# A change to a kernel

A Trainium2 kernel in Tile. Each change is traced through the code before it is run; then its result is given, and at the end why.

## The inputs

From the reference program:

~~~python
D_MODEL = 1024
BATCH = 1
SEQ = 1024
DEPTH = 1
GDN_HEADS = 4
GDN_HEAD_DIM = 128
GDN_WIDTH = GDN_HEADS * GDN_HEAD_DIM
GDN_CONV = 4
GDN_CHUNK = 64
DIL_HEADS = 8
DIL_HEAD_DIM = 64
DIL_WIDTH = DIL_HEADS * DIL_HEAD_DIM
DIL_PATTERNS = ((128, 1), (512, 4), (2048, 16))
BAND_BLOCK = 128
MIX_WIDTH = GDN_WIDTH + DIL_WIDTH
IN_COLS = 3 * GDN_WIDTH + GDN_WIDTH + 2 * GDN_HEADS + 3 * DIL_WIDTH
D_FF = 2816
FFN_CONV = 3
EPS = 1e-6
kernel_name = "hymba_gdn_dilated_convffn"
_drawn_inputs = setup_inputs
def setup_inputs(seed: int = 0) -> dict:
    key = jax.random.key(seed)
    ks = jax.random.split(key, 14)
    f32 = jnp.float32
    x = jax.random.normal(ks[0], (BATCH, SEQ, D_MODEL), f32)
    norm1_w = 1.0 + 0.02 * jax.random.normal(ks[1], (DEPTH, D_MODEL), f32)
    w_in = jax.random.normal(ks[2], (DEPTH, D_MODEL, IN_COLS), f32) * D_MODEL ** -0.5
    conv_qkv_w = jax.random.normal(ks[3], (DEPTH, GDN_CONV, 3 * GDN_WIDTH), f32) * GDN_CONV ** -0.5
    a_log = jnp.log(jax.random.uniform(ks[4], (DEPTH, GDN_HEADS), f32, 1.0, 16.0))
    dt = jnp.exp(jax.random.uniform(ks[5], (DEPTH, GDN_HEADS), f32, math.log(1e-3), math.log(1e-1)))
    dt_bias = dt + jnp.log(-jnp.expm1(-dt))
    gdn_norm_w = 1.0 + 0.02 * jax.random.normal(ks[6], (DEPTH, GDN_HEAD_DIM), f32)
    w_out = jax.random.normal(ks[7], (DEPTH, MIX_WIDTH, D_MODEL), f32) * MIX_WIDTH ** -0.5
    norm2_w = 1.0 + 0.02 * jax.random.normal(ks[8], (DEPTH, D_MODEL), f32)
    w_up = jax.random.normal(ks[9], (DEPTH, D_MODEL, 2 * D_FF), f32) * D_MODEL ** -0.5
    ffn_conv_w = jax.random.normal(ks[10], (DEPTH, FFN_CONV, 2 * D_FF), f32) * FFN_CONV ** -0.5
    w_down = jax.random.normal(ks[11], (DEPTH, D_FF, D_MODEL), f32) * D_FF ** -0.5
    final_norm_w = 1.0 + 0.02 * jax.random.normal(ks[12], (D_MODEL,), f32)
    return {"x": x, "norm1_w": norm1_w, "w_in": w_in, "conv_qkv_w": conv_qkv_w,
            "a_log": a_log, "dt_bias": dt_bias, "gdn_norm_w": gdn_norm_w, "w_out": w_out,
            "norm2_w": norm2_w, "w_up": w_up, "ffn_conv_w": ffn_conv_w, "w_down": w_down,
            "final_norm_w": final_norm_w}
def setup_inputs(seed=0):
    import zlib
    import numpy as np
    out = dict(_drawn_inputs(seed))
    spreads = {}
    factors = {'norm1_w': 3.633, 'gdn_norm_w': 6.476, 'norm2_w': 12.03, 'final_norm_w': 8.342}
    for name, (base, spread) in spreads.items():
        noise = np.random.default_rng([zlib.crc32(name.encode()), seed]).standard_normal(out[name].shape)
        drawn = base * np.exp(spread * noise) if base else spread * noise
        out[name] = __import__('jax').numpy.asarray(drawn.astype(out[name].dtype))
    for name, factor in factors.items():
        out[name] = (out[name] * factor).astype(out[name].dtype)
    return out
~~~

## The kernel

This version passes the check below. Parts that the changes do not touch are left out, as marked.

~~~python
import numpy as np
from contextlib import ExitStack
import concourse.bass as bass
import concourse.tile as tile
from concourse import mybir
F32 = mybir.dt.float32
F32R = mybir.dt.float32r
AF = mybir.ActivationFunctionType
OP = mybir.AluOpType
AX = mybir.AxisListType
PSUM = bass.MemoryType.PSUM
DRAM = bass.MemoryType.DRAM
P = 128
S = 1024
KT = 8
H = 4
NCH = 8
FT = 22
NEG = -1.0e30
APART = 0.5
KSLACK = 1.0
EPS = 1e-6
SLOTS = {"kT": 2, "kU": 2, "dv": 2, "dw": 2, "kt": 4, "uy": 5, "qa": 4, "ev": 2, "go": 2, "Xa": 7, "Xb": 9}
TURNS = {"kT*": ("kT", "kU"), "dv*": ("dv", "dw"), "X": ("Xa",) * 7 + ("Xb",) * 9}
HTAGS = ("kU", "kU", "dw", "dw", "kt", "kt", "kt", "kt", "uy", "uy", "uy", "uy", "uy", "qa", "qa", "qa", "qa",
         "ev", "ev", "go", "go") + ("Xa",) * 7
R1TAGS = ("kU", "kt", "qa", "uy", "kt", "qa", "uy", "ev", "kU", "dw", "uy")
R2TAGS = ("kt", "kt", "uy", "uy", "qa", "qa", "ev", "go", "go", "dw", "Xa")
PTAGS = ("Xb",) * 9 + ("Xa",) * 2
TOKEN = "pe"
SLACK = 3.0
HOP = 0.5
ASLACK = 1.2
MSLACK = 1.5
PSLACK = 0.5
TSLACK = -1.0, -0.6
URGENT = 400
MGAP = 0.6
DENSE = ([("k", 3), ("V", 0), ("V", 1)] + [(c, h) for h in range(4) for c in "qv"]
         + [("a", p, i) for p in range(4) for i in range(2)] + [("z", h) for h in range(4)])
class Weave:
    def __init__(self):
        self.pe = 0.0
        self.free = {}
        self.ready = {}
        self.made = {}
        self.used = {}
        self.rings = {}
        self.streams = []
        self.done = set()
    def add(self, level, gen):
        self.streams.append([self.pe, level, len(self.streams), gen])
    def slot(self, tile, tag, bufs):
        ring = self.rings.setdefault(tag, [])
        name = tile.tensor.name
        self.ready[name] = self.used.get(ring[-bufs], 0.0) if len(ring) >= bufs else 0.0
        ring.append(name)
        return tile
    def slot_free(self, tag, bufs):
        ring = self.rings.get(tag, [])
        return self.used.get(ring[-bufs], 0.0) - self.pe if len(ring) >= bufs else 0.0
    def account(self, engine, us, outs, ins, lag):
        names = [a.tensor.name for a in outs + ins]
        free = max(self.free.get(engine, 0.0), self.pe)
        t = max([free] + [d.get(n, 0.0) for n in names for d in (self.ready, self.made)]) + us
        self.free[engine] = free + us
        for n in names:
            self.used[n] = max(self.used.get(n, 0.0), t + lag)
        for a in outs:
            self.ready[a.tensor.name] = t + lag
    def product(self, us, out, *ins):
        names = [a.tensor.name for a in ins] + [out.tensor.name]
        self.pe = max([self.pe] + [self.ready.get(n, 0.0) for n in names]) + us
        for n in names:
            self.used[n] = max(self.used.get(n, 0.0), self.pe + 0.25)
        self.made[out.tensor.name] = self.pe + 0.25
    def need(self, *tiles, slack=0.0):
        return max([0.0] + [self.ready.get(t.tensor.name, 0.0) for t in tiles]) - self.pe + slack
    def until(self, name):
        while name not in self.done:
            yield 0.3
    def run(self):
        idle = 0
        while self.streams:
            ready = [s for s in self.streams if s[0] <= self.pe]
            if not ready:
                self.pe = min(s[0] for s in self.streams)
                idle += 1
                assert idle < 4000, [(s[3].__name__, s[0]) for s in self.streams]
                continue
            s = min(ready, key=lambda s: s[1:3])
            before = self.pe
            try:
# ... lines 94 to 98 left out
class Engine:
    def __init__(self, wv, eng, name, fixed, per, lag=0.28, first=None):
        self.args = wv, eng, name, fixed, per, lag, first
    def __getattr__(self, op):
        wv, eng, name, fixed, per, lag, first = self.args
        def call(*a, **kw):
            aps = [x for x in a + tuple(kw.values()) if hasattr(x, "tensor")]
            acc = [kw["accum_out"]] if "accum_out" in kw else []
            n = float(np.prod(aps[0].shape[1:]))
            us = 0.3 + 0.165 * n if kw.get("op") == OP.pow else fixed + per * n
            if "func" not in kw and acc and name == "scalar" and a[2] == AF.Square:
                us += 0.15
            wv.account(name, us, aps[:1] + acc, aps[1:], lag)
            if first is None:
                return getattr(eng, op)(*a, **kw)
            with first(offset=URGENT):
                return getattr(eng, op)(*a, **kw)
        return call
def hybrid_layer(tc, I, out):
# ... lines 118 to 126 left out
    cp = es.enter_context(tc.tile_pool(name="cp", bufs=1))
    wp = es.enter_context(tc.tile_pool(name="wp", bufs=1))
    lp = es.enter_context(tc.tile_pool(name="lp", bufs=1))
    sp = es.enter_context(tc.tile_pool(name="sp", bufs=1))
    pp_ = es.enter_context(tc.tile_pool(name="pp", bufs=2, space=PSUM))
    dp = es.enter_context(tc.tile_pool(name="dp", bufs=1, space=DRAM))
    def tile_(pool, shape, dt, name, tag, bufs):
        return wv.slot(pool.tile(list(shape), dt, name=name, tag=tag, bufs=bufs), tag, bufs)
    turns = {}
    def A(name, tag, dt=F32, shape=(P, 1024)):
        if tag in TURNS:
            i = turns[tag] = turns.get(tag, -1) + 1
            tag = TURNS[tag][i % len(TURNS[tag])]
        return tile_(lp, shape, dt, name, tag, SLOTS[tag])
    def X(name, dt=F32R):
        return A(name, "X", dt)
    def const(name, shape, src=None):
        t = cp.tile(list(shape), F32, name=name)
        if src is not None:
            sy.dma_start(t, src)
        return t
    order = mybir.DependencyInfo(mybir.DependencyClass.NoSync, mybir.DependencyReason.DATA)
    def after(inst, anchor, reason="keeps a slot free until it is needed"):
        tc.add_manual_dep(inst.ins, anchor.ins.name, order, reason=reason)
    def mm(dst, lhs, rhs, us, start=True, stop=True, **kw):
        tc.stamp_issue_order_token(nc.tensor.matmul(dst, lhs, rhs, start=start, stop=stop, **kw).ins, TOKEN)
        wv.product(us, dst, lhs, rhs)
    def tp(dst, src):
        tc.stamp_issue_order_token(nc.tensor.transpose(dst, src, ident).ins, TOKEN)
        wv.product(0.11, dst, src)
    def mm3(dst, lhs, rhs, first, last, **kw):
        us = 0.2135 * rhs[0].shape[-1] / 512
        mm(dst, lhs[0], rhs[0], us, first, False, **kw)
        mm(dst, lhs[0], rhs[1], us, False, False, **kw)
        mm(dst, lhs[1], rhs[0], us, False, last, **kw)
    def split(src, hi, lo):
        ac.activation(hi, src, AF.Copy)
        return ve.tensor_tensor(lo, src, hi.bitcast(F32), op=OP.subtract)
    def raw_weight(src, n=1024):
        st = tile_(wp, [P, n], F32, "wst", "wst", 2)
        sy.dma_start(st, src)
        return st
    def weight(src, n=1024, st=None):
        if st is None:
            st = raw_weight(src, n)
        hi = tile_(wp, [P, n], F32R, "whi", "whi", 2)
        lo = tile_(wp, [P, n], F32R, "wlo", "wlo", 2)
        split(st, hi, lo)
        return hi, lo
    def wk(src, st=None):
        return [t.rearrange("p (k m) -> p k m", k=KT) for t in weight(src, st=st)]
# ... lines 178 to 182 left out
    def rsqrt(dst, src, n):
        po_.tensor_tensor(dst, src, mhalf[:, :n], op=OP.pow)
    mixer = dp.tile([8, P, S], F32, name="mixer")
    mdram = dp.tile([H, 32, 1024], F32, name="mdram")
    gdram = dp.tile([NCH * H, P], F32, name="gdram")
    xdram = dp.tile([H, 32, 1024], F32, name="xdram")
    xtdram = dp.tile([H, 32, 1024], F32, name="xtdram")
    apark = dp.tile([4, 2, P, S], F32, name="apark")
    vpark = dp.tile([S, 512], F32, name="vpark")
    qpark = dp.tile([H, P, S], F32, name="qpark")
    atpark = dp.tile([H, P, S], F32, name="atpark")
    xpark = dp.tile([KT, P, S], F32, name="xpark")
    upark = dp.tile([FT, P, S], F32, name="upark")
    def bank(tag, name="ps"):
        return tile_(pp_, (P, 512), F32, name, tag, 2)
    def next_bank(tag, *tiles, slack=0.0):
        while max(wv.need(*tiles), wv.slot_free(tag, 2)) + slack > 1e-3:
            yield max(wv.need(*tiles), wv.slot_free(tag, 2)) + slack
        return bank(tag)
    def half(i):
        return slice(i * 512, i * 512 + 512)
    def v8(t):
        return t.rearrange("p (c t) -> p c t", c=NCH)
    warm = tile_(sp, [P, P], F32, "warm", "r1", 1)
    ve.memset(warm, 1.0)
    xs, xts = [], []
    acc = A("acc", "go")
    wk0 = []
    def split_x(xt, k, sl):
        hi, lo = xs[k]
        ac.activation(hi[:, sl], xt[:, sl], AF.Copy, scale=n1[:, k:k + 1])
        ve.scalar_tensor_tensor(lo[:, sl], xt[:, sl], n1[:, k:k + 1], hi[:, sl].bitcast(F32), op0=OP.mult,
                                op1=OP.subtract)
    for k in range(KT):
        xt = A("xt", ("kT*", "dv*")[k % 2])
        xts.append(xt)
        if k % 2 == 0:
            wst = tile_(wp, [P, 2, 384], F32, "wst", "wst", 2)
            whi, wlo = [A(nm, "uy", F32R, (P, 2, 384)) if k < 4 else A(nm, "kt", F32R, (P, 2, 384))
                        for nm in ("whi", "wlo")]
            wk0.append((whi, wlo))
        xs.append((X("xhi"), X("xlo")))
        if k == 0:
            sy.dma_start(wst[:, 0, :], I["w0"][0, :, 0])
# ... lines 227 to 233 left out
        else:
# ... lines 235 to 239 left out
            split_x(xt, k, slice(0, S))
        sq = A("sq", "qa")
        ac.activation(sq, xt, AF.Square)
        if k == 0:
# ... lines 244 to 267 left out
    ve.tensor_tensor(wba[:, :, :8], wba[:, :, :8], n1[:, :, None].to_broadcast([P, KT, 8]), op=OP.mult)
    barow = A("barow", "go")
    wbank = bank("atr", "warm")
    for _ in range(18):
        mm(wbank[:, :P], warm, warm, 0.3)
    pst = [bank(t) for t in ("hf", "asc", "ch") for _ in range(2)]
    def first():
        for k in range(KT):
            w = wk0[k // 2]
            for i in range(6) if k else (0, 2, 4, 1, 3, 5):
                yield wv.need(*xs[k], *w)
                m, h = divmod(i, 2)
                wm = [t[:, k % 2, m * P:(m + 1) * P] for t in w]
                mm3(pst[i], wm, [t[:, half(h)] for t in xs[k]], k == 0, k == KT - 1)
        wv.done.add("first")
# ... lines 283 to 285 left out
        yield wv.need(acc, slack=8.0)
# ... lines 287 to 304 left out
    beta = sp.tile([P, NCH, H], F32, name="beta")
    gc = sp.tile([P, NCH, H], F32, name="gc")
    ngam = sp.tile([P, NCH, H], F32, name="ngam")
    ngc = sp.tile([P, NCH, H], F32, name="ngc")
    def gates():
# ... lines 310 to 317 left out
        yield wv.need(barow, slack=2.0)
        pt = yield from next_bank("atr", barow)
# ... lines 320 to 324 left out
        ba = sp.tile([P, NCH, 8], F32, name="ba")
# ... lines 326 to 330 left out
        zt = sp.tile([P, NCH, H], F32, name="zt")
        ve.tensor_tensor(zt, ba[:, :, H:], dtb[:, None, :].to_broadcast([P, NCH, H]), op=OP.add)
        az = sp.tile([P, NCH, H], F32, name="az")
# ... lines 334 to 337 left out
        ea = sp.tile([P, H], F32, name="ea")
        ac.activation(ea, alog, AF.Exp)
        g = sp.tile([P, NCH, H], F32, name="g")
        ve.scalar_tensor_tensor(g, az, -1.0, ea[:, None, :].to_broadcast([P, NCH, H]), op0=OP.mult,
                                       op1=OP.mult)
        pt = yield from next_bank("atr", g)
# ... lines 344 to 353 left out
        wv.done.add("gates")
    def scaled(pair, name, by_class=False, tag="ev", t=None, hs=(0, 1)):
        if t is None:
            t = A(name, tag)
        for h in hs:
            sl = half(h)
            if by_class:
                ve.tensor_tensor(t[:, sl].rearrange("p (n c u) -> p n u c", n=4, c=4),
                                        pair[h].rearrange("p (n u c) -> p n u c", n=4, c=4),
                                        rstdB[:, sl].rearrange("p (n u c) -> p n u c", n=4, c=4), op=OP.mult)
            else:
                ve.tensor_tensor(t[:, sl], pair[h], rstdB[:, sl], op=OP.mult)
        return t
    klast = []
    kends = {}
    def conv_silu(xr, j, name, tag):
        y = A(name, tag)
        ac.activation(y, xr, AF.Copy, scale=gcw[:, j, 3:4])
        for d in (1, 2, 3):
            inst = ve.scalar_tensor_tensor(y[:, d:], xr[:, :S - d], gcw[:, j, 3 - d:4 - d], y[:, d:],
                                           op0=OP.mult, op1=OP.add)
            if j // 4 == 1 and d == 2 and klast:
                after(inst, klast[-1], "the keys before go first")
        if j // 4 != 1:
            ac.activation(y, y, AF.Silu)
            return y
        th = ac.activation(xr, y, AF.Tanh, scale=0.5)
        klast.append(ve.scalar_tensor_tensor(y, xr, 1.0, y, op0=OP.add, op1=OP.mult))
        kends[j - 4] = th, klast[-1]
        return y
    def silu2(xr, name):
        y = A(name, "ev")
        ac.activation(y, xr, AF.Tanh, scale=0.5)
        ve.scalar_tensor_tensor(y, y, 1.0, xr, op0=OP.add, op1=OP.mult)
        return y
    def small(name, bufs=2):
        return tile_(sp, (P, NCH), F32, name, name, bufs)
    G = [dict() for _ in range(H)]
    T = {}
    gated = {}
    def first_keys():
        xr = [scaled(pst[2 * h:2 * h + 2], "xr", tag=("ev", "ev", "qa")[h]) for h in range(3)]
        for h in range(3):
            T["k", h] = conv_silu(xr[h], 4 + h, "kT", "kT*")
            wv.add(3, kprep(h))
            yield wv.need(T["k", h])
    def dense():
# ... lines 401 to 403 left out
        srcs, tiles = [], 0
        for col in DENSE:
            if col[0] == "V":
                srcs += [I["wv"][j] for j in range(4)]
            else:
                srcs.append(I["wi"][tiles])
                tiles += 1
        place = [0]
        raw = [raw_weight(srcs[0])]
        nxt = [weight(None, st=raw.pop())]
        raw.append(raw_weight(srcs[1]))
        def take():
            w = nxt.pop()
            i = place[0] = place[0] + 1
            if i < len(srcs):
                nxt.append(weight(None, st=raw.pop()))
            if i + 1 < len(srcs):
                raw.append(raw_weight(srcs[i + 1]))
            return w
        def values_by_token(g):
# ... lines 424 to 432 left out
            for i in range(0, 4, 2):
                vx = A("vx", "ev", shape=(P, 2, 512))
                for e in range(2):
                    c = 4 * g + i + e
# ... lines 437 to 440 left out
        for i, col in enumerate(DENSE):
# ... lines 442 to 449 left out
            for hh in range(2):
                pt = bank("hf")
                yield wv.need(pt, *w)
                for k in range(KT):
                    mm3(pt, [t[:, k, :] for t in w], [t[:, half(hh)] for t in xs[k]], k == 0, k == KT - 1)
                    yield 0.0
                pair.append(pt)
                if hh == 0:
                    xr = A("aqkv" if kind == "a" else "xr", "go" if kind == "k" else "ev")
                scaled(pair, "xr", kind == "a", t=xr, hs=(hh,))
            if kind == "k":
                T["k", h] = conv_silu(xr, 4 + h, "kT", "kT*")
                wv.add(3, kprep(h))
            elif kind == "q":
                q = conv_silu(xr, h, "qT", "qa")
                wv.add(4, qprep(h, q))
            elif kind == "v":
                v = conv_silu(xr, 8 + h, "vT", "qa")
                wv.add(4, vprep(h, v))
            elif kind == "z":
                og = gated[h] = A("og", "kT*")
                sy.dma_start(og, mixer[h])
                ve.tensor_tensor(og, og, silu2(xr, "zz"), op=OP.mult)
# ... lines 473 to 476 left out
    def tokens(src, dst, scale=None, ss=None):
        for hh in range(2):
            pt = yield from next_bank("atr", src)
            for c in range(4):
                i = 4 * hh + c
                tp(pt[:, c * P:(c + 1) * P], src[:, i * P:(i + 1) * P])
            if dst is not None and scale is None:
                ua.activation(dst[:, half(hh)], pt, AF.Copy)
            for c in range(4):
                i = 4 * hh + c
                if scale is not None:
                    ua.activation(dst[:, i * P:(i + 1) * P], pt[:, c * P:(c + 1) * P], AF.Copy,
                                         scale=scale[:, i:i + 1])
                if ss is not None:
                    sq = tile_(sp, [P, P], F32, "sq", ("osq", "w2", "w3")[i % 3], 1)
                    ua.activation(sq, pt[:, c * P:(c + 1) * P], AF.Square, accum_out=ss[:, i:i + 1])
        return dst
    def kprep(h):
        d = G[h]
        kT = T["k", h]
        yield from wv.until("gates")
        yield wv.need(gc)
        dec = A("dec", ("dv", "dw")[h % 2])
        gend = small("gend")
        gel = small("gel")
# ... lines 502 to 514 left out
        ac.activation(ge, gel, AF.Exp)
        yield wv.need(kT, slack=SLACK + 1.5 * (h == 0))
        ssk = small("ssk")
        d["ktok"] = yield from tokens(kT, A("ktok", "kt"), None, ssk)
        ve.tensor_scalar(ssk, ssk, 4.0 * EPS, None, op0=OP.add)
        nk = small("nk", 4)
# ... lines 521 to 525 left out
        ve.tensor_tensor(ke, bp, eg, op=OP.mult)
        um = A("um", "uy", shape=(P, NCH, P))
        for c0 in range(0, NCH, 4):
            pt = yield from next_bank("atr", slack=KSLACK * (c0 == h == 0))
            for c in range(4):
                cs = slice((c0 + c) * P, (c0 + c + 1) * P)
                mm(pt[:, c * P:(c + 1) * P], kT[:, cs], kT[:, cs], 0.215)
            for c in range(4):
                i = c0 + c
# ... lines 535 to 537 left out
        for r in range(4):
            b = slice(32 * r, 32 * r + 32)
            sy.dma_start(md[r], um[b, :, b])
        d.update(kT=kT, dec=dec, ge=ge, nk=nk, bp=bp, ke=ke, um=um)
        wv.done.add(("k", h))
        if all(("k", i) in wv.done for i in range(H)):
            forward_sub()
    def qprep(h, qT):
        d = G[h]
        yield from wv.until(("k", h))
        yield wv.need(qT, slack=SLACK)
# ... lines 549 to 552 left out
        rsqrt(rq, ssq, NCH)
        at = A("at", "qa", shape=(P, NCH, P))
        for c0 in range(0, NCH, 4):
            pt = yield from next_bank("atr")
            for c in range(4):
                cs = slice((c0 + c) * P, (c0 + c + 1) * P)
                mm(pt[:, c * P:(c + 1) * P], d["kT"][:, cs], qT[:, cs], 0.215)
            for c in range(4):
                i = c0 + c
# ... lines 562 to 569 left out
    def vprep(h, vT):
        yield from wv.until(("q", h))
        yield wv.need(vT, slack=SLACK)
        G[h]["vtok"] = yield from tokens(vT, A("vtok", ("dv", "dw")[h % 2]), G[h]["nk"])
        wv.done.add(("v", h))
    def forward_sub():
        mt_t = A("mt", "go")
        sy.dma_start(mt_t, mdram.rearrange("h p f -> (h p) f"))
        mt = mt_t.rearrange("p (j i) -> p j i", j=32)
        xi_t = A("xi", "go")
        xi = xi_t.rearrange("p (i c) -> p i c", i=32)
        tmp = tile_(sp, [P, 256], F32, "tmp", "t1", 1)
# ... lines 582 to 598 left out
    def apart():
        while wv.pe < mlast[0] + MGAP:
            yield mlast[0] + MGAP - wv.pe
    def merge(pair, anchor):
# ... lines 603 to 605 left out
        yts = [G[h].pop("um") for h in hs2]
        x64 = A("x64", "go", shape=(P, 2, NCH, 64))
        after(po_.memset(x64, 0.0), anchor)
        xd = xdram[2 * pair:2 * pair + 2].rearrange("h (c r) (i j) -> r i (h c) j", r=4, i=32)
# ... lines 610 to 625 left out
                for a, b in halves:
                    mm(w1v[b, e, c, :], yts[e][a, c, b], x64[a, e, c, 0:32], 0.03)
            mlast[0] = wv.pe
        for b, op in ((halves[0][1], True), (halves[1][1], False)):
            if op:
                ac.activation(w1[b], w1v[b], AF.Copy)
            else:
                ve.tensor_copy(w1[b], w1v[b])
        y1p = bank(tag)
        yield wv.need(y1p, w1, slack=MSLACK)
        y1v = y1p.rearrange("p (h c j) -> p h c j", h=2, c=NCH)
        for e in range(2):
            yield from apart()
            for c in range(NCH):
                for a, b in halves:
                    mm(y1v[a, e, c, :], w1[b, e, c, :], yts[e][b, c, b], 0.03)
                b = halves[0][1]
                mm(y1v[b, e, c, :], yts[e][b, c, b], w1[b, e, c, :], 0.03)
            mlast[0] = wv.pe
        for a, b in halves:
            for e in range(2):
                ac.activation(yts[e][a, :, b], y1v[a, e], AF.Copy, scale=-1.0)
        ve.tensor_scalar(x64[32:64, :, :, 0:32], y1v[32:64], -1.0, None, op0=OP.mult)
        lo, up = slice(0, 64), slice(64, 128)
        w2p = [bank(tag) for _ in range(2)]
        yield wv.need(*w2p, x64, *yts, slack=MSLACK)
        w2 = []
        for e in range(2):
            yield from apart()
            w2v = w2p[e].rearrange("p (c j) -> p c j", c=NCH)
            for c in range(NCH):
                mm(w2v[up, c, :], yts[e][lo, c, up], x64[lo, e, c, :], 0.11)
            mlast[0] = wv.pe
            w2.append(tile_(sp, [P, NCH, 64], F32, "w2", "t2", 2))
            if e == 0:
                ac.activation(w2[e][up], w2v[up], AF.Copy)
            else:
                ve.tensor_copy(w2[e][up], w2v[up])
        for e in range(2):
            y2p = bank(tag)
            yield wv.need(y2p, w2[e], slack=MSLACK)
            yield from apart()
            y2v = y2p.rearrange("p (c j) -> p c j", c=NCH)
            for c in range(NCH):
                mm(y2v[lo, c, :], w2[e][up, c, :], yts[e][up, c, up], 0.11)
            mlast[0] = wv.pe
            if e == 0:
                ac.activation(yts[e][lo, :, up], y2v[lo], AF.Copy, scale=-1.0)
            else:
                ve.tensor_scalar(yts[e][lo, :, up], y2v[lo], -1.0, None, op0=OP.mult)
            G[hs2[e]]["yt"] = yts[e]
            wv.done.add(("m", hs2[e]))
    def chain_load(h, s):
        t = A("qat", "go" if s == 1 and h < 2 else "qa", shape=(P, 2, 512))
        sy.dma_start(t[:, 0, :], qpark[h][:, half(s)])
        sy.dma_start(t[:, 1, :], atpark[h][:, half(s)])
        return t
    ct = []
    def chain(h):
        for i in range(H):
            yield from wv.until(("m", i))
            yield from wv.until(("v", i))
        d = G[h]
        kT, ktok, vtok, yt, ge, rq, gq, ke = [d[n] for n in ("kT", "ktok", "vtok", "yt", "ge", "rq", "gq", "ke")]
        if not ct:
            ct.append(A("ct", "uy", shape=(P, 8, P)))
        sts = ct[0][:, 2 * h:2 * h + 2, :]
        qa = chain_load(h, 0)
        ps = bank(("asc", "ch")[h // 2])
        ms = small("ms", 4)
        tg = str(h)
        st = None
        for c in range(NCH):
            cs = slice(c * P, (c + 1) * P)
            if c == 2 and h < 2:
                qb = chain_load(h, 1)
            if c == 3 and h >= 2:
                yield from wv.until(("c", h - 2, 3))
                qb = chain_load(h, 1)
            if c == 4:
                qa = qb
            qT, at = [qa[:, i, (c % 4) * P:(c % 4 + 1) * P] for i in range(2)]
            if c == 0:
                r = vtok[:, cs]
                yield wv.need(ps, vtok, yt)
            else:
                yield wv.need(ps, st, slack=HOP)
                mm(ps[:, 0:P], kT[:, cs], st, 0.215)
                r = tile_(sp, [P, P], F32, "r", "r" + tg, 1)
                uv.scalar_tensor_tensor(r, ps[:, 0:P], ngam[:, c, h:h + 1], vtok[:, cs], op0=OP.mult, op1=OP.add)
                yield wv.need(r, slack=HOP)
            mm(ps[:, P:2 * P], yt[:, c, :], r, 0.215)
            w = tile_(sp, [P, P], F32, "w", "w" + tg, 1)
            if c < NCH - 1:
                wke = tile_(sp, [P, P], F32, "wke", "r" + tg, 1)
                uv.tensor_scalar(wke, ps[:, P:2 * P], ke[:, c:c + 1], None, op0=OP.mult)
            ua.activation(w, ps[:, P:2 * P], AF.Copy)
            if c < NCH - 1:
                yield wv.need(wke, slack=HOP)
                mm(ps[:, 2 * P:3 * P], ktok[:, cs], wke, 0.215)
                sn = sts[:, c % 2, :]
                if c == 0:
                    uv.tensor_copy(sn, ps[:, 2 * P:3 * P])
                else:
                    uv.scalar_tensor_tensor(sn, st, ge[:, c:c + 1], ps[:, 2 * P:3 * P], op0=OP.mult, op1=OP.add)
            yield wv.need(w, qa, slack=HOP)
            po = yield from next_bank("atr")
            if c:
                mm(po[:, P:2 * P], qT, st, 0.215)
            mm(po[:, :P], at, w, 0.215)
            ua.activation(vtok[:, cs], po[:, :P], AF.Copy, scale=rq[:, c:c + 1])
            if c:
                uv.scalar_tensor_tensor(vtok[:, cs], po[:, P:2 * P], gq[:, c:c + 1], vtok[:, cs], op0=OP.mult,
                                        op1=OP.add)
            if c < NCH - 1:
                st = sn
            osq = tile_(sp, [P, P], F32, "osq", "osq", 1)
            ua.activation(osq, vtok[:, cs], AF.Square, accum_out=ms[:, c:c + 1])
            wv.done.add(("c", h, c))
        ve.tensor_scalar(ms, ms, 1.0 / 128, EPS, op0=OP.mult, op1=OP.add)
        rsqrt(ms, ms, NCH)
        po_.tensor_tensor(v8(vtok), v8(vtok), ms[:, :, None].to_broadcast([P, NCH, P]), op=OP.mult)
        wv.add(1, finish(h, vtok))
    def finish(h, osb):
        for hh in range(2):
            pt = yield from next_bank("atr", osb)
            for c in range(4):
                i = 4 * hh + c
                tp(pt[:, c * P:(c + 1) * P], osb[:, i * P:(i + 1) * P])
            ot = tile_(sp, [P, 512], F32, "ot", "t2", 2)
            ac.activation(ot, pt, AF.Copy, scale=gw2)
            sy.dma_start(mixer[h][:, half(hh)], ot)
        wv.done.add(("o", h))
    def by_block(t):
        return t.rearrange("p (n c u) -> p n c u", n=NCH, c=4)
    def att_load(pi):
        qT, kT = [A(nm, "uy") for nm in ("qT", "kT")]
        for i, t in enumerate((qT, kT)):
            sy.dma_start(t, apark[pi, i])
        vn, vc = A("vn", "kt"), A("vc", "kt")
        cols = slice(pi * P, (pi + 1) * P)
        by_class = vpark.rearrange("(n u c) d -> c u n d", n=NCH, c=4)
        for c in range(4):
            sy.dma_start(v8(vn)[32 * c:32 * c + 32], by_class[c][:, :, cols])
        rows = vpark.rearrange("(b p c) d -> b p c d", b=2, c=4)
        for b in range(2):
            sy.dma_start(vc.rearrange("p (b c d) -> p b c d", b=2, c=4)[:, b], rows[b][:, :, cols])
        return qT, kT, vn, vc
    HALVES = (slice(0, 64), slice(64, 128))
    def attention():
        for h in range(2):
            yield from wv.until(("c", h, NCH - 1))
        mk = A("mk", "go", shape=(P, 448))
        sy.dma_start(mk, I["mk"])
        for h in range(H):
            yield from wv.until(("o", h))
        for g in range(2):
            yield from wv.until(("V", g))
        yield from wv.until(("a", 0, 1))
        cur = att_load(0)
        def scores(pair):
            for it, tag in zip(pair, ("asc", "atr")):
                n = it["n"]
                it["k0"] = max(n - 1, 0) * P
                it["near"] = (n + 1) * P - it["k0"]
                it["far"] = max(n - 1, 0) * 32
                it["wd"] = it["far"] + it["near"]
                it["ps"] = [bank(tag) for _ in range(2)]
            yield wv.need(*pair[0]["ps"], *pair[1]["ps"], pair[0]["q"], pair[0]["k"])
            for it in pair:
                n, k0, far, wd = it["n"], it["k0"], it["far"], it["wd"]
                for e, er in enumerate(HALVES):
                    mm(it["ps"][e][:, far:wd], it["q"][er, n * P:(n + 1) * P], it["k"][er, k0:k0 + wd - far],
                       0.00085 * (wd - far))
            for it in pair:
                n, far = it["n"], it["far"]
                for c in range(4 if far else 0):
                    o = slice(32 * c, 32 * c + 32)
                    for e, er in enumerate(HALVES):
                        mm(it["ps"][e][o, :far].rearrange("p (n u) -> p n u", u=32),
                           it["q"][er, n * P + 32 * c:n * P + 32 * c + 32], by_block(it["k"])[er, :far // 32, c, :],
                           0.00022 * far, tile_position=(64 * e, 32 * c))
                softmax(it)
        def softmax(it):
            pss, wd = it.pop("ps"), it["wd"]
            sm = it["sm"] = A("sm", "dv*", shape=(P, 2, 512))
            mx = tile_(sp, [P, 4], F32, "mx", "mx", 4)
            mn, den = mx[:, :2], mx[:, 2:]
            for e in range(2):
                uv.tensor_tensor_reduce(out=sm[:, e, :wd], in0=pss[e][:, :wd], in1=mk[:, 448 - wd:], scale=-0.125,
                                        scalar=-NEG, op0=OP.add, op1=OP.min, accum_out=mn[:, e:e + 1])
            for e in range(2):
                ua.activation(sm[:, e, :wd], sm[:, e, :wd], AF.Exp, bias=mn[:, e:e + 1], scale=-1.0,
                              accum_out=den[:, e:e + 1])
            uv.reciprocal(den, den)
            for e in range(2):
                uv.tensor_scalar(sm[:, e, :wd], sm[:, e, :wd], den[:, e:e + 1], None, op0=OP.mult)
        def turn(pair):
            pts = A("pt", "dv*", shape=(P, 4, 256))
            for b, (it, tag) in enumerate(zip(pair, ("asc", "atr"))):
                sm, near, far = it["sm"], it["near"], it["far"]
                nf = -(-far // P)
                it["pt"] = []
                for e in range(2):
                    pt = pts[:, 2 * b + e, :]
                    it["pt"].append(pt)
                    pp = bank(tag)
                    yield wv.need(pp, sm, slack=TSLACK[b])
                    for i in range(near // P):
                        tp(pp[:, i * P:(i + 1) * P], sm[:, e, far + i * P:far + (i + 1) * P])
                    for i in range(nf):
                        tp(pp[:, near + i * P:near + (i + 1) * P], sm[:, e, i * P:(i + 1) * P])
                    uv.tensor_copy(pt[:, :near], pp[:, :near])
                    for i in range(nf):
                        rows = min(far - i * P, P)
                        ua.activation(it["pb"][e][:rows, it["u"], i, :], pp[:rows, near + i * P:near + (i + 1) * P],
                                      AF.Copy)
        def values(pair):
            yield wv.need(pair[0]["po"], *pair[0]["pt"], slack=-PSLACK)
            for it in pair:
                u = it["u"]
                for i in range(it["near"] // P):
                    for e, er in enumerate(HALVES):
                        mm(it["po"][er, u * P:(u + 1) * P], v8(it["vn"])[:, it["k0"] // P + i, er],
                           it["pt"][e][:, i * P:(i + 1) * P], 0.11, u == 0 and i == 0, False, skip_group_check=True)
        def merge_classes(g):
            vcv = g["vc"].rearrange("p (b c d) -> p b c d", b=2, c=4)
            po, hh = g["po"], g["hh"]
            yield wv.need(*g["pb"], slack=-PSLACK)
            parts = (((0, 128, 0), (1, 64, 2)) if hh else ((0, 64, 2),))
            for b, rows, u in parts:
                for c in range(4):
                    for e, er in enumerate(HALVES):
                        mm(po[er].rearrange("p (u t) -> p u t", u=4)[:, u:, 32 * c:32 * c + 32],
                           vcv[:rows, b, c, er], g["pb"][e][:rows, u:, b, 32 * c:32 * c + 32], 0.11 - 0.028 * u,
                           False, c == 3 and b == hh, skip_group_check=True)
        def give(g):
            po, hh = g["po"], g["hh"]
            oT = tile_(sp, [P, 512], F32, "oT", "t2", 2)
            ve.tensor_copy(oT.rearrange("p (n u c) -> p n c u", n=4, c=4),
                           po.rearrange("p (n c u) -> p n c u", n=4, c=4))
            if g["pi"] < 3 or hh == 0:
                sy.dma_start(mixer[4 + g["pi"]][:, half(hh)], oT)
            else:
                last["oT"] = oT
            if hh == 1:
                wv.done.add(("o", 4 + g["pi"]))
        pipe = []
        def advance(pair):
            done = pipe.pop() if pipe else None
            if done is not None:
                yield from turn(done)
            if pair is not None:
                yield from scores(pair)
                pipe.append(pair)
            if done is not None:
                yield from values(done)
                if done[1]["u"] == 3:
                    yield from merge_classes(done[0]["g"])
                    give(done[0]["g"])
        for pi in range(4):
            q, k, vn, vc = cur
            for hh in range(2):
                if hh == 1 and pi < 3:
                    yield from wv.until(("a", pi + 1, 1))
                    cur = att_load(pi + 1)
                po = bank("ch")
                pb = [A("pb", "qa", shape=(P, 4, 1 + hh, P)) for _ in range(2)]
                if pi == 3 and hh == 1:
                    wv.done.add("last group")
                for t in pb:
                    for rows, b in (((slice(96, 128), 0), (slice(32, 64), 1)) if hh else ((slice(32, 64), 0),)):
                        po_.memset(t[rows, 0 if b < hh else 2, b, :], 0.0)
                g = dict(po=po, pb=pb, hh=hh, pi=pi, vc=vc)
                for u in (0, 2):
                    yield from advance([dict(n=4 * hh + i, u=i, q=q, k=k, vn=vn, po=po, pb=pb, g=g)
                                        for i in (u, u + 1)])
        yield from advance(None)
        wv.done.add("attention")
    ots = {}
    last = {}
    x1 = {}
    MORDER = (0, 4, 1, 5, 2, 6, 3, 7)
    def load_residual(m):
        x1[m] = A("x1", "kT")
        sy.dma_start(x1[m], I["xT"][m * P:(m + 1) * P, :])
    def mixer_splits():
        yield from wv.until("dense")
        load_residual(MORDER[0])
        load_residual(MORDER[1])
        wv.done.add("residual")
        for i in range(8):
            yield from wv.until(("o", i))
            ots[i] = (X("ohi"), X("olo"))
            if i < H:
                split(gated[i], *ots[i])
            else:
                src = A("ot", "ev")
                for h in range(2):
                    sl = half(h)
                    if i < 7 or h == 0:
                        sy.dma_start(src[:, sl], mixer[i][:, sl])
                    split(src[:, sl] if i < 7 or h == 0 else last["oT"], *[t[:, sl] for t in ots[i]])
            yield wv.need(*ots[i])
            wv.done.add(("ot", i))
    fcw = tile_(sp, (P, 2 * FT, 3), F32, "fcw", "fcw", 1)
    sy.dma_start(fcw, I["fcw"])
    n2 = const("n2", [P, KT], I["n2"])
    fw = const("fw", [P, KT], I["fw"])
    def out_proj():
        yield from wv.until("dense")
        ws = [wk(I["wo"][m]) for m in MORDER[:2]]
        yield from wv.until("last group")
        yield from wv.until("residual")
        pts = {}
        todo = [(k, j) for k in range(8) for j in range(2)]
        while todo:
            now = [a for a in todo if ("ot", a[0]) in wv.done and (a[1] == 0 or "attention" in wv.done)]
            if not now:
                yield 0.3
                continue
            k, j = now[0]
            todo.remove(now[0])
            m, w = MORDER[j], ws[j]
            if m not in pts:
                pts[m] = [bank(("hf", "ch")[j]) for _ in range(2)]
            for h in range(2):
                yield wv.need(pts[m][h], *w, *ots[k])
                mm3(pts[m][h], [t[:, k, :] for t in w], [t[:, half(h)] for t in ots[k]], k == 0, k == 7)
        for j, m in enumerate(MORDER):
            w = ws.pop(0)
            for h in range(2):
# ... lines 958 to 963 left out
                else:
                    pt = pts[m][h]
                ve.tensor_tensor(x1[m][:, half(h)], x1[m][:, half(h)], pt, op=OP.add)
            if j + 2 < 8:
                ws.append(wk(I["wo"][MORDER[j + 2]]))
                load_residual(MORDER[j + 2])
            elif j == 6:
# ... lines 971 to 975 left out
    B = {n: [None] * 4 for n in ("B11", "B21", "B22", "T1", "T2", "T3", "T4")}
    hcount = [0]
    def block(name, tag):
        t = A(name, tag, F32R, (P, 2, 512))
        return t[:, 0, :], t[:, 1, :]
    def hblock(name, i):
        b = B[name][i] = block(name, HTAGS[hcount[0]])
        hcount[0] += 1
        return b
    def split_block(b, src):
        ac.activation(b[0], src, AF.Copy)
        ve.tensor_tensor(b[1], src, b[0].bitcast(F32), op=OP.subtract)
    def residual(m):
        sy.dma_start(xpark[m], x1[m])
        t = hb[m] = A("hb", "dv")
        for h in range(2):
            ac.activation(t[:, half(h)], x1[m][:, half(h)], AF.Copy, scale=n2[:, m:m + 1])
# ... lines 993 to 1014 left out
    def rms2_power():
        ps = bank("atr")
        for c in range(NCH):
            mm(ps[:, c:c + 1], rstdB[:, c * P:(c + 1) * P], ones[:, :1], 0.215)
        rs = sp.tile([P, NCH], F32, name="rs")
        ve.tensor_scalar(rs, ps[:, :NCH], 1.0 / 1024, EPS, op0=OP.mult, op1=OP.add)
        rsqrt(rs, rs, NCH)
        return rs
    def rms2_spread(rs):
        for h in range(2):
            pb = bank("atr")
            for c in range(4):
                tp(pb[:, c * P:(c + 1) * P], rs[:, 4 * h + c:4 * h + c + 1].to_broadcast([P, P]))
            ve.tensor_copy(rstdB[:, half(h)], pb)
    W = {}
    raws = {}
    def load_up(n):
        raws[n] = []
        for gu in range(2):
            t = tile_(wp, [P, 1024], F32, "wst", "wst" if gu == 0 or n == 0 else "whi", 2)
            sy.dma_start(t, I["wu"][n, gu])
            raws[n].append(t)
    def up_weights(n, names):
        g, u = raws[n]
        w = W.setdefault(n, {})
        g0, g1, u0, u1 = g[:, :512], g[:, 512:], u[:, :512], u[:, 512:]
        if "A11" in names:
# ... lines 1042 to 1045 left out
            else:
                for name in ("A11", "S2", "S1"):
                    w[name] = block(name, "Xb")
            split_block(w["A11"], g0)
            ve.tensor_tensor(g0, g0, u0, op=OP.subtract)
            ve.tensor_tensor(u0, u0, u1, op=OP.add)
            split_block(w["S1"], u0)
        if "A22" in names:
            if n == 0:
                w["S2"] = block("S2", "Xb")
            ve.tensor_tensor(u0, u1, g0, op=OP.subtract)
            split_block(w["S2"], u0)
            pairs = [[A("pair", "Xb", F32R) for _ in range(2)] for _ in range(2)]
            split_block(pairs[0], g)
            ve.tensor_tensor(u0, g1, u0, op=OP.subtract)
# ... lines 1061 to 1063 left out
    def up_first():
        load_up(0)
        up_weights(0, ("A11", "S1"))
    PRODUCTS = {"P1": ("A11", "B11"), "P2": ("A12", "B21"), "P3": ("S4", "B22"), "P4": ("A22", "T4"),
                "P5": ("S1", "T1"), "P6": ("S2", "T2"), "P7": ("S3", "T3")}
    def up_product(n, name, pt, first=True, last=True, ks=range(4)):
        wn, hn = PRODUCTS[name]
        w = W[n][wn]
        for k in ks:
            yield wv.need(pt, w[0], w[1], *B[hn][k][:2])
            mm3(pt, [t[:, k * P:(k + 1) * P] for t in w[:2]], B[hn][k][:2], first and k == 0, last and k == 3,
                skip_group_check=True)
    def up(n, before):
        xg, xu = A("xg", "kT"), A("xu", "kT")
        pa = bank("asc", "pa")
        yield from up_product(n, "P1", pa, True, False)
        p1 = tile_(sp, [P, 512], F32, "p1", "t2", 2)
        ac.activation(p1, pa, AF.Copy)
        if before is not None:
            yield from before()
        pc = bank("ch", "pc")
        if before is None:
            yield from up_product(n, "P5", pc, True, False)
            pd = bank("hf", "pd")
# ... lines 1088 to 1090 left out
        ac.activation(u2, pa, AF.Copy)
        if before is None:
            yield from up_product(n, "P2", pd, False, ks=(3,))
            rs = rms2_power()
        else:
            yield from up_product(n, "P5", pc, True, False)
        yield from up_product(n, "P7", pa, False, False)
        if before is None:
            rms2_spread(rs)
        else:
# ... lines 1101 to 1108 left out
        def rest():
            yield from up_product(n, "P3", pc, False)
            ve.tensor_tensor(xg[:, half(1)], u2, pc, op=OP.add)
            del W[n]
            up_tail(n, xg, xu)
        ve.tensor_tensor(xu, xu, rstdB, op=OP.mult)
        last["rest"] = rest
    def up_tail(n, xg, xu):
        ys = []
        for gu, xr in ((1, xu), (0, xg)):
            j = gu * FT + n
            if gu == 0:
                ve.tensor_tensor(xr, xr, rstdB, op=OP.mult)
            y = A("y", "dv")
            ac.activation(y, xr, AF.Copy, scale=fcw[:, j, 2:3])
            for d in (1, 2):
                ve.scalar_tensor_tensor(y[:, d:], xr[:, :S - d], fcw[:, j, 2 - d:3 - d], y[:, d:],
                                               op0=OP.mult, op1=OP.add)
            ys.append(y)
        yu, yg = ys
        ac.activation(yg, yg, AF.Silu)
        ve.tensor_tensor(yg, yg, yu, op=OP.mult)
        sy.dma_start(upark[n], yg)
    UORDER = ("A11", "S1", "S2", "S3", "A12", "S4", "A22")
# ... lines 1133 to 1147 left out
    HT = FT // 2
# ... lines 1149 to 1152 left out
    LAST = 5
    def raw_tile(name, tag, src, n=2):
        t = tile_(wp, [P, n, 512], F32, name, tag, 2)
        sy.dma_start(t, src)
        return t
    def wd_rows(j, mg):
        v = I["wd"].rearrange("(e j p) c -> j p e c", e=2, p=P)
        return v[j, :, :, mg * 512:mg * 512 + 512]
    def acts(name, tag, j, hh):
        t = A(name, tag, shape=(P, 2, 512))
        sy.dma_start(t, upark.rearrange("(e j) p t -> j p e t", e=2)[j, :, :, half(hh)])
        return t
    def split_pair(src):
        hi, lo = [], []
        for d in (hi, lo):
            d.append(A("pr", PTAGS[pcount[0] % len(PTAGS)], F32R, (P, 2, 512)))
            pcount[0] += 1
        split_block((hi[0], lo[0]), src)
        return [(hi[0][:, i, :], lo[0][:, i, :]) for i in range(2)]
    def split_one(src, tag=None):
        if tag is None:
            tag = PTAGS[pcount[0] % len(PTAGS)]
            pcount[0] += 1
        t = A("pr", tag, F32R, (P, 2, 512))
        b = t[:, 0, :], t[:, 1, :]
        split_block(b, src)
        return b
    def prep(stage, j):
        if stage == 0:
            g = raw_tile("wd", ("wst", "whi")[j % 2], wd_rows(j, 0))
            r = R1[j] = acts("r1", R1TAGS[j], j, 0)
            ops[stage, j] = list(zip(split_pair(g), split_pair(r)))
            q = R2[j] = A("r2", R2TAGS[j], shape=(P, 2, 512))
            sy.dma_start(q[:, 0, :], upark[j][:, half(1)])
            ve.tensor_tensor(r[:, 0, :], q[:, 0, :], r[:, 0, :], op=OP.subtract)
# ... lines 1188 to 1207 left out
        else:
            a = raw_tile("wa", ("wst", "whi")[j % 2], wd_rows(j, 1)[:, 1:2], 1)
            ops[stage, j] = [(split_one(a[:, 0, :]), split_one(R1[j][:, 1, :], R2TAGS[j]))]
    def load_x1(mg, hh):
        for m in range(4 * mg, 4 * mg + 4):
            if not hh:
                x1h[m] = A("x1h", ("kT", "kT", "dv", "dv", "Xa", "Xa", "Xa", "Xa")[m])
            sy.dma_start(x1h[m][:, half(hh)], xpark[m][:, half(hh)])
    def down(pd, i, op, sl, first, last_):
        (whi, wlo), (hhi, hlo) = op
        c = slice(i * P, (i + 1) * P)
        mm3(pd[:, sl], (whi[:, c], wlo[:, c]), (hhi[:, sl], hlo[:, sl]), first, last_, skip_group_check=True)
    def part(m, hh, sl):
        return slice(512 * hh + sl.start, 512 * hh + sl.stop)
    def add_to(pd, m, hh, sl):
        x = x1h[m][:, part(m, hh, sl)]
        ve.tensor_tensor(x, x, pd[:, sl], op=OP.add)
    def complete(m, hh, sl):
        sp_ = part(m, hh, sl)
        x = x1h[m][:, sp_]
        sq = tile_(sp, [P, 512], F32, "sq3", "t2", 2)
        ac.activation(sq[:, sl] if m else rstdB[:, sp_], x, AF.Square)
        if m:
            ve.tensor_tensor(rstdB[:, sp_], rstdB[:, sp_], sq[:, sl], op=OP.add)
    def final_norm(hh, sl, tags, between=None):
# ... lines 1233 to 1239 left out
        rsqrt(rs[:, :n_], rs[:, :n_], n_)
        if between is not None:
            between()
        pb = bank(tags[1])
# ... lines 1244 to 1249 left out
    STEPS = [(s_, j) for s_ in range(4) for j in range(HT)]
    XLOADS = {6: (0, 0), 12: (1, 0), 14: (0, 1), 16: (1, 1)}
    ADDS = (((0, 0), (0, 0)), ((0, 1), (1, 1)), ((1, 1), (0, 1)))
    def mlp_down():
        yield from wv.until("up")
        whole = slice(0, 512)
        pa = [bank(t, "dw") for t in ("asc", "atr") for _ in range(2)]
        pb = [bank(t, "dw") for t in ("hf", "ch") for _ in range(2)]
        def down_step(stage, j):
            for e, (op, pds) in enumerate(zip(ops[stage, j], (pa, pb))):
# ... lines 1260 to 1281 left out
        def last_product(i, sl):
            for j in range(HT - LAST, HT):
                down(pa[i], i, ops[3, j][0], sl, False, j == HT - 1)
            add_to(pa[i], 4 + i, 0, sl)
            complete(4 + i, 0, sl)
# ... lines 1287 to 1312 left out
    def tile_of(c):
        return w[:, c:c + 128].reshape(8, 128, 128).transpose(1, 0, 2).reshape(128, 1024)
# ... lines 1315 to 1347 left out
def kernel(**inputs):
    import concourse.bacc as bacc
    from concourse.bass_utils import run_bass_kernel_spmd
    arrays = host_inputs(inputs)
    nc = bacc.Bacc("TRN2", target_bir_lowering=False, num_devices=1)
    I = {n: nc.dram_tensor(f"in_{n}", a.shape, mybir.dt.from_np(a.dtype), kind="ExternalInput").ap()
         for n, a in arrays.items()}
    out = nc.dram_tensor("out_xT", (1024, S), F32, kind="ExternalOutput").ap()
    with tile.TileContext(nc, schedule_with_timeline_sim=True) as tc:
        hybrid_layer(tc, I, out)
    r = run_bass_kernel_spmd(nc, [{f"in_{n}": a for n, a in arrays.items()}], core_ids=[0])
    return np.ascontiguousarray(r.results[0]["out_xT"].T).reshape(1, S, 1024)
~~~

## The check

Each version is built for the chip and then run in the instruction-level simulator with its race detector on. The run must end, and the outputs must be finite and agree with the reference within bounds. A version can fail by a data race, a semaphore race, a deadlock, NaN or inf, wrong values, a read of memory that it has not written, or a refusal by the build. The simulator fills memory that was never written with NaN and refuses most reads of bytes that still belong to an earlier tile. Tile gives a tile its slot at its first write; tiles of one tag take their slots in the order in which the code first writes them, while other ready work may be reordered; a deadlock over slots is found when the kernel is built. The race detector takes semaphore waits and drains, with what follows from them, as order. Queue order serves between TensorE's matmuls and transposes, except in the row-tile case below; on another engine it does not order a compute instruction's write after an earlier compute instruction's read, whatever the distance. It also counts as data races, when nothing orders them, two engines on one PSUM bank and 32-partition quadrant, reads included; two matmuls from different row tiles of one tiling mode into one bank and quadrant; and two Pool instructions in which different Q7 cores both read or both write the same 16 partitions, the cores being counted from each operand's start partition. A wait on an engine's compute instruction covers its earlier compute instructions. Most reads of SBUF or PSUM bytes last written under another tensor's name are refused, padding included.

## Change 1, to the kernel above

~~~diff
--- before.py
+++ after.py
@@ -20,12 +20,12 @@
 APART = 0.5
 KSLACK = 1.0
 EPS = 1e-6
-SLOTS = {"kT": 2, "kU": 2, "dv": 2, "dw": 2, "kt": 4, "uy": 5, "qa": 4, "ev": 2, "go": 2, "Xa": 7, "Xb": 9}
+SLOTS = {"kT": 2, "kU": 2, "dv": 2, "dw": 2, "kt": 4, "uy": 4, "ux": 1, "qa": 4, "ev": 2, "go": 2, "Xa": 7, "Xb": 9}
 TURNS = {"kT*": ("kT", "kU"), "dv*": ("dv", "dw"), "X": ("Xa",) * 7 + ("Xb",) * 9}
-HTAGS = ("kU", "kU", "dw", "dw", "kt", "kt", "kt", "kt", "uy", "uy", "uy", "uy", "uy", "qa", "qa", "qa", "qa",
+HTAGS = ("kU", "kU", "dw", "dw", "kt", "kt", "kt", "kt", "uy", "uy", "uy", "uy", "ux", "qa", "qa", "qa", "qa",
          "ev", "ev", "go", "go") + ("Xa",) * 7
 R1TAGS = ("kU", "kt", "qa", "uy", "kt", "qa", "uy", "ev", "kU", "dw", "uy")
-R2TAGS = ("kt", "kt", "uy", "uy", "qa", "qa", "ev", "go", "go", "dw", "Xa")
+R2TAGS = ("kt", "kt", "uy", "ux", "qa", "qa", "ev", "go", "go", "dw", "Xa")
 PTAGS = ("Xb",) * 9 + ("Xa",) * 2
 TOKEN = "pe"
 SLACK = 3.0
@@ -688,7 +688,7 @@
         d = G[h]
         kT, ktok, vtok, yt, ge, rq, gq, ke = [d[n] for n in ("kT", "ktok", "vtok", "yt", "ge", "rq", "gq", "ke")]
         if not ct:
-            ct.append(A("ct", "uy", shape=(P, 8, P)))
+            ct.append(A("ct", "ux", shape=(P, 8, P)))
         sts = ct[0][:, 2 * h:2 * h + 2, :]
         qa = chain_load(h, 0)
         ps = bank(("asc", "ch")[h // 2])
@@ -821,7 +821,7 @@
             for e in range(2):
                 uv.tensor_scalar(sm[:, e, :wd], sm[:, e, :wd], den[:, e:e + 1], None, op0=OP.mult)
         def turn(pair):
-            pts = A("pt", "dv*", shape=(P, 4, 256))
+            pts = A("pt", "ux", shape=(P, 4, 256))
             for b, (it, tag) in enumerate(zip(pair, ("asc", "atr"))):
                 sm, near, far = it["sm"], it["near"], it["far"]
                 nf = -(-far // P)
@@ -873,12 +873,11 @@
         pipe = []
         def advance(pair):
             done = pipe.pop() if pipe else None
-            if done is not None:
-                yield from turn(done)
             if pair is not None:
                 yield from scores(pair)
                 pipe.append(pair)
             if done is not None:
+                yield from turn(done)
                 yield from values(done)
                 if done[1]["u"] == 3:
                     yield from merge_classes(done[0]["g"])
~~~

### Trace

1. The diff, in order.
 - `SLOTS`: "uy" goes from 5 slots to 4, and "ux" appears with 1.
 - `HTAGS`: entry 12 moves from "uy" to "ux".
 - `R2TAGS`: entry 3 moves from "uy" to "ux".
 - `chain`: `ct` moves to "ux".
 - `turn`: `pts` moves from "dv*" to "ux".
 - `advance`: `scores(pair)` and `pipe.append` now precede `turn(done)`; this touches `sm` (dv/dw), PSUM tags asc/atr, `pts`, `pb` and `po`.

2. Space and names. `A` looks up `SLOTS[tag]`; "ux" is there and is absent from `TURNS`. Its tiles are (P,8,128), (P,4,256) and (P,2,512), all 4096 bytes per partition. 5 slots became 4+1, so the total is unchanged.

3. Start of "uy". The printed users are `whi`/`wlo` for k=0 and k=2, four tiles, then four `um`. Formerly `um` of head 0 could take a fifth slot. Now it waits for the first projection's weights. Does that projection wait on `um`? `first()` needs only `xs` and `wk0`, and the keys of heads 0 to 2 that feed `kprep` come from its banks. No cycle. The four `um` live on as `yt` until the chains end, filling the 4 slots; `ct` has its own.

4. `ct` to `pts` in the single "ux" slot. `ct` is first written by `uv.tensor_copy(sn, ...)` at c=0, and its last readers are the products at c=7. `attention` waits for all four ("o", h), each set after its chain, so every access to `ct` is emitted before `pts`. Each head reads `st` only after that step's write, so the shared tile has no unwritten read.

5. Attention loads on 4 "uy" slots. `att_load(0)` takes two, `att_load(1)` at pi=0, hh=1 two more. `att_load(2)` at pi=1, hh=1 needs pi=0's pair: its last scores (n=6,7) were emitted in the last advance of pi=0. `att_load(3)` is alike. At most 4 are live. `vn`/`vc` on 4 "kt" slots: pi=0's last values and `merge_classes` come in the first advance of pi=1, before `att_load(2)`.

6. `sm` under the new order. Trip 0: scores(0) makes two `sm`, one dv and one dw. Trip 1: scores(1) makes two more while pair 0 is unread; dv and dw have 2 slots each, so 4 fit. Then turn(0) and values(0). Trip 2: scores(2) needs pair 0's slots, read by turn(0), already emitted. Last trip, `advance(None)`: turn(15), values(15). Would the old tag for `pts` have overfilled this? Two pairs take four slots, and `pts` no longer asks for a fifth.

7. `pts` with one slot. turn(n) writes a new tile by `uv.tensor_copy(pt[:, :near], ...)`. The old one's readers are the matmuls of values(n-1), emitted an advance earlier. The copy waits for them through the tile release; those matmuls stand before turn(n)'s transposes on TensorE and need nothing from turn(n). No cycle. For n=0 `near` is 128 and `values` reads one block; otherwise 256 and two. All are written under the new name.

8. PSUM. scores(n+1) takes two asc and two atr banks. Their earlier holders are turn(n-1)'s transposes, emptied by copies into `pts` and `pb`. Can those copies wait on scores(n+1)? The `pts` copy waits only on values(n-2). Then turn(n) reuses banks after `tensor_tensor_reduce` has read scores(n+1); that writes `sm`, whose slots step 6 shows free. Distinct live tiles keep distinct banks.

9. `pb` and `po`. A group's two `pb` are allocated while the previous group's last pair is in `pipe`: 2+2 fit 4 "qa" slots. The group before has had `merge_classes` and `give`. `po` on two "ch" banks goes the same way. `turn` still precedes `values` of its pair, so `it["pt"]` exists and `pb` is filled before the class merge.

10. Feed-forward part. `HTAGS` has 4 "uy" and 1 "ux"; `pts` is finished before this. Stage 0: R2[2], R1[3], R1[6], R1[10] are four "uy", R2[3] one "ux". R2[3] must wait for block 12 rather than any of five; that block's readers are up products, which need no R2.

11. Stage 3: `split_one(R1[j][:, 1, :], R2TAGS[j])` takes "ux" at j=3. Is R2[3] dead? Its later readers are in left-out lines of `prep`. In the passing version the five "uy" slots held R1[3], R1[6], R1[10], R2[2], R2[3]; at j=2 and j=3 the three R1 tiles are still wanted, by the printed `R1[j]` reads at j=3, 6 and 10. So the new tiles took the R2 slots, which points to R2[3] being finished (unless the j=2 tile was itself already released).

12. Hidden lines of `merge`, `kprep`, `norms` and `up_weights` might name "uy"; they are not printed and nothing is concluded from them.

13. The riskiest new access is the write of `pts` into its only slot; it closes because `yield from values(done)` emits every reader before the next `turn`. The four `sm` slots close too. The forecast is a pass.

Verdict before the run: it passes the check (chance of passing: 88 in 100).

### Result

The version passed the check. It also gave the right result on a Trainium2 chip.

## Why change 1 passed

A near version deadlocked:

~~~text
DeadlockException: Deadlock detected!
Tile T4_5415 (needed by I-5416, InstActivation from kernel.py::113) is waiting for a slot of tag 'uy' of pool 'lp' (bufs=4); all of that tag's slots are held by B21_5408, T1_5330, T2_5405, T3_5411.
Tile x1_5563 (needed by I-5564, InstDMACopy from kernel.py::113) is waiting for a slot of tag 'kT' of pool 'lp' (bufs=2); all of that tag's slots are held by x1_5397, x1_5485.
Tile hb_5566 (needed by I-5567, InstActivation from kernel.py::113) is waiting for a slot of tag 'dv' of pool 'lp' (bufs=2); all of that tag's slots are held by hb_5400, hb_5488.
[cut]
~~~

From that version to this one:

~~~diff
--- before.py
+++ after.py
@@ -23,5 +23,5 @@
 SLOTS = {"kT": 2, "kU": 2, "dv": 2, "dw": 2, "kt": 4, "uy": 4, "ux": 1, "qa": 4, "ev": 2, "go": 2, "Xa": 7, "Xb": 9}
 TURNS = {"kT*": ("kT", "kU"), "dv*": ("dv", "dw"), "X": ("Xa",) * 7 + ("Xb",) * 9}
-HTAGS = ("kU", "kU", "dw", "dw", "kt", "kt", "kt", "kt", "uy", "uy", "uy", "uy", "uy", "qa", "qa", "qa", "qa",
+HTAGS = ("kU", "kU", "dw", "dw", "kt", "kt", "kt", "kt", "uy", "uy", "uy", "uy", "ux", "qa", "qa", "qa", "qa",
          "ev", "ev", "go", "go") + ("Xa",) * 7
 R1TAGS = ("kU", "kt", "qa", "uy", "kt", "qa", "uy", "ev", "kU", "dw", "uy")
~~~

The tightest place is `HTAGS`. `hblock` makes 28 blocks, seven names in `B` times four, and `up_product` reads `B[hn][k]` for each n in `up`, so each block holds its slot through the up projection. No slot can turn over inside that set: every tag may appear in `HTAGS` at most as often as `SLOTS` allows. The version fills this exactly: kU 2, dw 2, kt 4, uy 4, ux 1, qa 4, ev 2, go 2, Xa 7.

The near version kept five "uy" entries with `"uy": 4`. Its message shows T4_5415 refused while B21_5408, T1_5330, T2_5405 and T3_5411 hold all four. Those holders are read in every `up`, so none is released before the last one, and that comes after earlier products that read T4 (P4 pairs "A22" with "T4"). The waits on x1_5563 and hb_5566 are likely consequences. Moving one entry to "ux" gives the fifth block the slot that `pts` has finished with. The slot rule comes from the message; the block lifetimes come from the code.

The attention reorder also closes: four `sm` tiles fit two dv plus two dw slots because `pts` left "dv*", and `values(done)` emits all readers of the single `pts` before the next `turn`.

The trace in hindsight. The forecast was right. Steps 6 and 7 decided the attention reorder, and their counts hold: four `sm` tiles in four slots, one `pts` at a time. Step 10 counted "4 "uy" and 1 "ux"" in `HTAGS` but did not say that all blocks are live together, nor compare every tag with `SLOTS`; that is the fault of the near version. Step 11 rested on left-out lines and an inference about R2[3]; the pass settles that its slot comes free in this build. Step 12's doubt over unseen "uy" users is settled for the build too. The chip run also gave the right result.

To carry over. When a change splits a pool tag or cuts its slots, count each tag in a list of tiles that stay live together, such as `HTAGS`, against `SLOTS`; an unchanged space total does not show that they fit.
